# A change to a kernel

A Trainium2 kernel in raw Bass. Each change is traced through the code before it is run; then its result is given, and at the end why.

## The inputs

From the reference program:

~~~python
D_MODEL = 1024
BATCH = 1
SEQ = 128
DEPTH = 2
DEC_BATCH = 1
DEC_SEQ = 256
PAST_LEN = 128
GRID_W = 64
HA = 4
DHA = 64
A_W = HA * 2 * DHA
POOL_WINDOWS = (2, 4, 8, 16)
POOL_G = 4
POOL_GC = 128
POOL_W = POOL_G * POOL_GC
HC = 8
KVC = 2
REPC = HC // KVC
DHC = 64
WINDOW = 128
C_W = HC * DHC
N_BRANCH = 3
BRANCH_W = 512
QBLK = 128
SPLITS = (A_W, A_W, A_W, POOL_W, C_W, KVC * DHC, KVC * DHC)
IN_W = sum(SPLITS)
ROPE_BASE = 10000.0
ROT_HALF = 32
D_FF = 2816
N_EXP = 8
TOP_K = 2
D_FF_E = 1408
N_DENSE = (DEPTH + 1) // 2
N_MOE = DEPTH // 2
EPS = 1e-6
NEG_INF = -1e30
kernel_name = "hybrid_diffusion_prefix_step"
F32 = jnp.float32
_drawn_inputs = setup_inputs
def setup_inputs(seed: int = 0) -> dict:
    key = jax.random.key(seed)
    ks = iter(jax.random.split(key, 40))
    def nrm(shape, scale=1.0):
        return jax.random.normal(next(ks), shape, F32) * scale
    def gain(shape):
        return 1.0 + nrm(shape, 0.05)
    D = D_MODEL
    return {
        "x_prompt": nrm((BATCH, SEQ, D)),
        "x_sample": nrm((DEC_BATCH, DEC_SEQ, D)),
        "cache_diff_k": nrm((DEC_BATCH, DEPTH, PAST_LEN, HA, 2, DHA)),
        "cache_diff_v": nrm((DEC_BATCH, DEPTH, PAST_LEN, HA, 2 * DHA)),
        "cache_win_k": nrm((DEC_BATCH, DEPTH, PAST_LEN, KVC, DHC)),
        "cache_win_v": nrm((DEC_BATCH, DEPTH, PAST_LEN, KVC, DHC)),
        "c": nrm((DEC_BATCH, D)),
        "c_ctx": nrm((D,)),
        "w_ada": nrm((DEPTH, D, 6 * D), 0.5 * D ** -0.5),
        "b_ada": nrm((DEPTH, 6 * D), 0.01),
        "norm1_g": gain((DEPTH, D)),
        "norm2_g": gain((DEPTH, D)),
        "w_in": nrm((DEPTH, D, IN_W), D ** -0.5),
        "w_gate": nrm((DEPTH, D, N_BRANCH * D), D ** -0.5),
        "lam_p": nrm((DEPTH, 4, DHA), 0.1),
        "subln_g": gain((DEPTH, 2 * DHA)),
        "w_pool": nrm((DEPTH, POOL_G, POOL_GC, POOL_GC), POOL_GC ** -0.5),
        "pool_scale": gain((DEPTH, POOL_W)),
        "sink": nrm((DEPTH, HC), 0.5),
        "w_branch": nrm((DEPTH, N_BRANCH, BRANCH_W, D), BRANCH_W ** -0.5),
        "w_out": nrm((DEPTH, D, D), D ** -0.5),
        "w_ff_gate": nrm((N_DENSE, D, D_FF), D ** -0.5),
        "w_ff_up": nrm((N_DENSE, D, D_FF), D ** -0.5),
        "w_ff_down": nrm((N_DENSE, D_FF, D), D_FF ** -0.5),
        "w_router": nrm((N_MOE, D, N_EXP), D ** -0.5),
        "w_ex_gate": nrm((N_MOE, N_EXP, D, D_FF_E), D ** -0.5),
        "w_ex_up": nrm((N_MOE, N_EXP, D, D_FF_E), D ** -0.5),
        "w_ex_down": nrm((N_MOE, N_EXP, D_FF_E, D), D_FF_E ** -0.5),
        "final_g": gain((D,)),
    }
def setup_inputs(seed=0):
    import zlib
    import numpy as np
    out = dict(_drawn_inputs(seed))
    spreads = {}
    factors = {'cache_win_k': 3.122,
     'cache_win_v': 3.073,
     'b_ada': 2.898,
     'subln_g': 4.454,
     'pool_scale': 4.079,
     'sink': 22.681,
     'norm2_g': 2.674}
    for name, (base, spread) in spreads.items():
        noise = np.random.default_rng([zlib.crc32(name.encode()), seed]).standard_normal(out[name].shape)
        drawn = base * np.exp(spread * noise) if base else spread * noise
        out[name] = __import__('jax').numpy.asarray(drawn.astype(out[name].dtype))
    for name, factor in factors.items():
        out[name] = (out[name] * factor).astype(out[name].dtype)
    return out
~~~

## The kernel

This version passes the check below. Parts that the changes do not touch are left out, as marked.

~~~python
import math
from contextlib import ExitStack
import numpy as np
import concourse.bass as bass
from concourse import mybir
F32 = mybir.dt.float32
F32R = mybir.dt.float32r
ALU = mybir.AluOpType
ACT = mybir.ActivationFunctionType
X = mybir.AxisListType.X
P = 128
D = 1024
# ... lines 13 to 95 left out
    before = (q[:, None] < q[None, :]).astype(np.float32)
# ... lines 97 to 104 left out
def prefix_step_kernel(nc, a, outs, const):
    y_prompt, y_sample, new_dk, new_dv, new_wk, new_wv = outs
    ctx = ExitStack()
    with ctx:
# ... lines 109 to 141 left out
        epsc = place("epsc", [1])
# ... lines 143 to 167 left out
        fin = place("fin", [2, BLK])
# ... lines 169 to 243 left out
        init_in, ones_set = sem("init_in"), sem("ones_set")
# ... lines 245 to 452 left out
        def _(pool):
            pool.memset(epsc[:, :], EPS)
            pool.memset(ones[:, :], 1.0).then_inc(ones_set, 1)
# ... lines 456 to 522 left out
        def _(pe):
# ... lines 524 to 918 left out
                    def column(s, ks):
                        w = [x[:, s % RING, :].rearrange("p (w k c) -> p w k c", w=2, k=KD) for x in (whi, wlo)]
                        for j in range(2):
                            for k in ks:
                                mm = mm3(ps[:, 2 * (s % 2) + j, 0:T], [y[:, j, k, :] for y in w],
                                         [y[:, k, :] for y in (hhi, hlo)], k == 0, k == KD - 1)
                        if KD - 1 in ks:
                            mm.then_inc(mm_done, 1)
                    pe.wait_ge(first_ready, 1)
                    for s in range(2):
                        pe.wait_ge(lo_done, u * UNIT + split_count(n0 + s + 1))
                        pe.wait_ge(unit_done, u * 8 + 2 * (s + 1))
                        column(s, (0,))
                    for p in range(4):
                        pe.wait_ge(h_ready, 4 + p + 1)
                        for s in range(2):
                            column(s, (2 * p, 2 * p + 1) if p else (1,))
                    for s in range(2, GU):
                        pe.wait_ge(lo_done, u * UNIT + split_count(n0 + s + 1))
                        pe.wait_ge(hid_done, u * GU + (s - 1))
                        column(s, range(KD))
                    for i, f in enumerate(DOWN):
                        s = GU + i
                        pe.wait_ge(lo_done, u * UNIT + split_count(n0 + s + 1))
                        w = [x[:, s % RING, 0:len(f) * D].rearrange("p (k c) -> p k c", c=D) for x in (whi, wlo)]
                        if i == 0:
                            pe.wait_ge(unit_done, u * 8 + 8)
                        pe.wait_ge(hid_done, u * GU + (f[-1] + 1))
                        if f[-1] < KF - 1:
                            for c, kf in enumerate(f):
                                for m in (4, 5, 6, 7, 2, 3, 0, 1) if kf == 0 else range(KD):
                                    if kf == 0 and m in (2, 0):
                                        pe.wait_ge(hid_done, u * GU + (GU - m // 2))
                                    mm = mm3(ps[:, m, 0:T], [y[:, c, m * P:(m + 1) * P] for y in w],
                                             [y[:, kf, :] for y in (hidhi, hidlo)], kf == 0, False)
                            mm.then_inc(mm_done, 1)
                            continue
                        for m in range(KD):
                            for c, kf in enumerate(f):
                                mm = mm3(ps[:, m, 0:T], [y[:, c, m * P:(m + 1) * P] for y in w],
                                         [y[:, kf, :] for y in (hidhi, hidlo)], False, kf == KF - 1)
                            mm.then_inc(down_m if m < KD - 1 else mm_done, 1)
            pe.wait_ge(const_in, 16)
            pe.wait_ge(init_in, 16 * n_init)
            for l in range(DEPTH):
                n = R_END if l == 0 else R_C
                mm = pe.transpose(ps[:, 6, l * P:l * P + n], vrows[0:n, l, :], ident[0:n, 0:n])
            mm.then_inc(v_tr, 1)
            pe.wait_ge(x_in, 32)
            for b in range(BLK):
                for k in range(KD):
                    mm = pe.transpose(ps[:, 2 * b + k // 4, k % 4 * P:(k % 4 + 1) * P], xtok[:, b, k * P:(k + 1) * P], ident)
                mm.then_inc(x_tr, 1)
            pe.wait_ge(silc_ready, 1)
            pe.wait_ge(pick_ready, 1)
            ada_pair(0)
            ada_end(0, 0)
            pe.wait_ge(x_ev, BLK)
            ada_pair(1)
            ada_end(0, 1)
            pe.wait_ge(ones_set, 1)
            mean_squares(0)
            ada_pair(2)
            ada_end(0, 2)
            for l in range(DEPTH):
                if l:
                    mean_squares(2 * l)
                input_projection(l)
                branch(l, 0)
                attention(l, 0)
                branch(l, 1)
                attention(l, 1)
                branch(l, 2)
                out_projection(l)
                mean_squares(2 * l + 1)
                if l == 0:
                    units()
                else:
                    router()
                    experts()
# ... lines 999 to 1004 stand in the diff
                raw_wait(act, n)
                if last_user(n, of_ada) >= 0:
                    act.wait_ge(mm_done, last_user(n, of_ada) + 1)
                act.activation(whi[:, n % RING, :], raw[:, n % RING, :], copy).then_inc(hi_done, 1)
            def ada_rows(phase):
                act.wait_ge(mm_done, ada_slot(phase, ADA_SLOTS[phase] - 1) + 1)
                act.activation(adarow[:, :], ps[:, 7, 0:256], copy).then_inc(ada_row, 1)
            def ada_group(g):
                bank = (7, 3)[g % 2]
                act.wait_ge(mm_done, 2 * g + 2)
                act.activation(adarow[:, :], ps[:, bank, 0:256], copy).then_inc(ada_row, 1)
                act.wait_ge(ada_turned, g + 1)
                dst = turned[:, 0, 0:2 * KD, :].rearrange("p (i k) v -> p k i v", i=2)[:, 2 * g:2 * g + 2]
                act.activation(dst, ps[:, bank, 256:320].rearrange("p (c i v) -> p c i v", c=2, v=2)[:, :, 0:2, :], copy
                               ).then_inc(ada_read, 1)
            def ada_end(phase):
                a0, a1 = ADA_AT[phase], ADA_AT[phase + 1]
                dst = turned[:, :, :, :].rearrange("p l n v -> p (l n v)")[:, 4 * a0:4 * a1]
                act.wait_ge(ada_turned, ada_turn(phase))
                act.activation(dst.rearrange("p (i c v) -> p c i v", c=2, v=2),
                               ps[:, 7, 256:320].rearrange("p (c i v) -> p c i v", c=2, v=2)[:, :, 0:a1 - a0, :], copy
                               ).then_inc(ada_read, 1)
            def square(m0, m1):
                act.activation(macc[:, m0:m1, :], xT[:, m0:m1, :], ACT.Square).then_inc(sq_done, 1)
            def root(i):
                act.wait_ge(ssq_done, i + 1)
                act.activation(rcol[:, 0, :], ps[:, sum_bank(i):sum_bank(i) + BLK, 0], ACT.Sqrt, scale=1.0 / D, bias=epsc[:, 0:1]).then_inc(rms_done, 1)
            def residual_turned(b):
                act.wait_ge(x2_tr, b + 1)
                act.activation(xtok2[:, b, :], ps[:, 2 * b:2 * b + 2, :].rearrange("p a c -> p (a c)"), copy).then_inc(x2_ev, 1)
            def modulate(i):
                l, which = i // 2, i % 2
                sh = (SH1, SH2)[which]
                for p in range(4):
                    if i == 3 and p in (0, 2):
                        for b in ((0, 1), (2,))[p // 2]:
                            residual_turned(b)
                    if i == 0:
                        if p == 1:
                            ada_group(2)
                        if p == 2:
                            hi(win_slot(0, 1))
                        if p == 3:
                            act.activation(lamp[:, :, :], lamp[:, :, :], ACT.Exp).then_inc(v_ev, 1)
                            ada_group(3)
                        act.wait_ge(mods_ready, p + 1)
                    single = p == 0 and i in (1, 2)
                    if single:
                        act.wait_ge(mod_done, 4 * i + 1)
                        act.activation(hhi[:, 0, :], macc[:, 0, :], copy).then_inc(first_high, 1)
                    act.wait_ge(xn_done, 4 * i + p + 1)
                    k = 2 * p + single
                    for v, t in ((0, slice(P, T)), (1, slice(0, P))):
                        act.activation(macc[:, k, t], macc[:, k, t], ACT.Identity,
                                       scale=amul[:, l, which, k, v:v + 1],
                                       bias=mods[:, l, sh + k, v:v + 1]).then_inc(chain_m, 1)
                    act.wait_ge(chain_m, 8 * i + 2 * p + 2)
                    act.wait_ge(mod_done, 4 * i + p + 1)
                    if i < 3:
                        ch = slice(k, 2 * p + 2)
                        act.activation(hhi[:, ch, :], macc[:, ch, :], copy).then_inc(hf_done, 1)
            def input_evac(l, u):
                out = proj_out(u)
                if u <= KV_C and u:
                    act.wait_ge(tr_done, N_TR * l + 2 * u)
                if u == Q_A and l:
                    act.wait_ge(kv_out, 16 * 4 * l)
                if u == Q_C:
                    act.wait_ge(kv_out, 16 * (4 * l + 1))
                for b in range(BLK):
                    if u == KV_C or b == BLK - 1:
                        act.wait_ge(mm_done, win_slot(l, PROJ_SLOTS[u][-1]) + 1)
                    else:
                        act.wait_ge(proj_block, block_turn(l, u, b))
                    if u == KV_C:
                        act.activation(stage[:, :, 0:P], out[:, :, 0:P], copy).then_inc(win_evac, 1)
                        act.activation(vtok[:, :, 512:640], out[:, :, P:256], copy).then_inc(win_evac, 1)
                        break
                    dst = vtok[:, b, 0:512] if u == V_A else utok[:, b, :] if u == U_B else stage[:, b, :]
                    act.activation(dst, out[:, b, :], copy).then_inc(win_evac, 1)
# ... lines 1085 to 1113 left out
                                   copy).then_inc(tr_evac, 1)
            def pool_copy(l):
                act.wait_ge(pool_mm, l + 1)
                act.activation(pooled[:, :, :], ps[:, 4:8, 0:T], copy).then_inc(pool_ev, 1)
            def pool_out(l):
                act.wait_ge(pooly_mm, l + 1)
                for g in range(4):
                    x = act.activation(oraw[:, g, :], ps[:, 4 + g, 0:T], copy, scale=cols[:, l, R_PS + g:R_PS + g + 1])
                    x.then_inc(chain_p, 1)
                act.wait_ge(chain_p, 4 * (l + 1))
                act.activation(ohi[:, :, :], oraw[:, :, :], copy).then_inc(oh_done, 1)
            def attention(l, kind):
                st0, it0, per, phase = 24 * l + 12 * kind, 36 * l + 12 * kind, 1 + kind, 2 + 2 * l + kind
                def exps(t):
                    p, nk = t % 2, (P if t % 3 == 0 else T)
                    act.wait_ge(nmax_done, st0 + t + 1)
                    if t >= 2:
                        act.wait_ge(tp_done, it0 + per * (t - 1))
                    for m in range(2):
                        x = act.activation(ebuf[:, p, m, 0:nk], ps[:, 2 * p + m, 0:nk], ACT.Exp,
                                           bias=small[:, p, m:m + 1], accum_out=small[:, p, 2 + m:3 + m])
                    if kind == 1:
                        x = act.activation(small[:, p, 6:8], small[:, p, 4:6], ACT.Exp)
                    x.then_inc(e_done, 1)
                def pt_copy(i):
                    act.wait_ge(tp_done, it0 + i + 1)
                    n = it0 + i
                    if n >= 2:
                        act.wait_ge(pv_done, n - 1)
                    nk = P if (i // per) % 3 == 0 else T
                    act.activation(pt[:, n % 2, 0:nk], ps[:, 4 + n % 2, 0:nk], copy).then_inc(pt_evac, 1)
                def o_copy(h):
                    act.wait_ge(pv_done, it0 + 3 * per * (h + 1))
                    act.activation(oraw[:, h, :], ps[:, 6, 0:T], copy).then_inc(o_evac, 1)
                if kind == 0:
                    act.wait_ge(kv_out, 16 * 4 * (l + 1))
                    act.wait_ge(o_ready, 3 * l + 1)
                else:
                    act.wait_ge(o_ready, 3 * l + 2)
                exps(0)
                for t in range(12):
                    if t + 1 < 12:
                        exps(t + 1)
                    if t == 10 and kind == 0:
                        hi(gate_slot(l, 1, 0, 0))
                    for m in range(per):
                        pt_copy(per * t + m)
                        if m == 0 and t % 3 == 0 and t >= 3:
                            o_copy(t // 3 - 1)
                    if t == 10 and kind == 1:
                        ada_rows(phase)
                    if t == 11 and kind == 0:
                        hi(gate_slot(l, 1, 0, 1))
                    if t >= 10 and kind == 1:
                        hi(gate_slot(l, kind + 1, 0, t - 10))
                o_copy(3)
                if kind == 0:
                    ada_rows(phase)
                else:
                    ada_end(phase)
                act.wait_ge(o_evac, 8 * l + 4 * kind + 4)
                if kind == 0:
                    act.activation(osq[:, :, :], oraw[:, :, :], ACT.Square).then_inc(osq_done, 1)
                    ada_end(phase)
                    act.wait_ge(oss_done, l + 1)
                    act.activation(osq[:, 3, :], ps[:, 4, 0:T], ACT.Sqrt, scale=1.0 / P, bias=epsc[:, 0:1]).then_inc(orms_done, 1)
                else:
                    o_high(l, kind)
            def o_high(l, kind):
                if kind == 0:
                    act.wait_ge(on_done, l + 1)
                act.wait_ge(mm_done, branch_slot(l, kind, 1) + 1)
                act.activation(ohi[:, :, :], oraw[:, :, :], copy).then_inc(oh_done, 1)
            def gate_out(l, o, half, j):
                n = gate_slot(l, o, half, j)
                act.wait_ge(mm_done, n + 1)
                i = 6 * l + 2 * o + half
                if i:
                    act.wait_ge(merge_done, i)
                act.activation(gbuf[:, 2 * j:2 * j + 2, :], pair(gate_pair(l, n)), ACT.Tanh, scale=0.5).then_inc(gate_evac, 1)
# ... lines 1194 to 1199 stand in the diff
                        used = len(DOWN[s - GU]) * D if GU <= s < UNIT else SLOT
                        act.activation(whi[:, s % RING, 0:used], raw[:, s % RING, 0:used], copy).then_inc(hi_done, 1)
                    for s in range(UNIT):
                        unit_hi(s + 2)
                        if s < GU:
                            act.wait_ge(mm_done, u * UNIT + (n0 + s + 1))
# ... lines 1206 to 1211 stand in the diff
            def expert_hi(s, q):
                n0, m = UNITS_AT[1], s % E_UNIT
                turn = q * (E_UNIT // MRAW * 16) + 16 * (s // MRAW + 1)
                act.wait_ge(mraw_in[m % MRAW], turn)
                act.wait_ge(mm_done, q * E_UNIT + (n0 + s - RING + 1))
                act.activation(whi[:, m % RING, 0:E_USED[m]], mraw[m % MRAW][:, 0:E_USED[m]], copy).then_inc(hi_done, 1)
            def gathered(n, done):
                act.wait_ge(xg_tr, n)
                act.wait_ge(mm_done, done)
                act.activation(xgh[:, :, :].rearrange("p k c -> p (k c)"), ps[:, 2:4, :].rearrange("p a c -> p (a c)"), copy
# ... lines 1222 to 1227 stand in the diff
                    if s in (2, 6, 10):
                        c = s // 4
                        act.wait_ge(mm_done, q * E_UNIT + (n0 + s))
                        act.wait_ge(val_done, q * 3 + (c + 3))
                        act.activation(esil[:, 0:CHUNKS[c]], ps[:, 2 * (c % 2), 0:CHUNKS[c]], ACT.Silu).then_inc(esil_done, 1)
                    if s in (6, 10, 14):
                        c = (s - 6) // 4
                        act.wait_ge(ht_done, q * 3 + (c + 1))
                        act.activation(ehh[:, 4 * c:4 * c + CHUNKS[c] // P, :].rearrange("p k c -> p (k c)"),
                                       ps[:, 6 + c % 2, 0:CHUNKS[c]], copy).then_inc(ehh_done, 1)
                    if s == 13 and more:
                        gathered(q + 2, q * E_UNIT + (n0 + E_GU))
                act.wait_ge(mm_done, q * E_UNIT + (n0 + E_UNIT))
                act.wait_ge(yd_out, q * 16 + 32)
                act.activation(ysb[:, 0:512], ps[:, 4, :], copy).then_inc(ya_ev, 1)
            def experts():
                act.activation(fin[:, 1, 0:1], epsc[:, :], copy).then_inc(ya_ev, 1)
                act.wait_ge(h2_out, 16)
                gathered(1, UNITS_AT[1])
                act.wait_ge(rt_sub, 1)
                act.activation(rsm[:, :, 8:16], rsm[:, :, 8:16], ACT.Exp).then_inc(rt_exp, 1)
                act.wait_ge(pos_ready, 1)
                last = act.value_load(tasks[0:1, NQ:NQ + 1], min_val=N_EXP - 1, max_val=MAX_TASKS - 1)
                with act.Fori(0, last) as q:
                    expert_task(q, True)
                expert_task(last, False)
                act.activation(fin[:, 1, 0:1], epsc[:, :], ACT.Sqrt)
                for b in range(BLK):
                    act.wait_ge(fin_x, b + 1)
                    act.activation(ysq[:, :], xtok2[:, b, :], ACT.Square, accum_out=fin[:, 0, b:b + 1]).then_inc(fin_sq, 1)
                    act.wait_ge(fin_sq, b + 1)
                    act.activation(fin[:, 1, b:b + 1], fin[:, 0, b:b + 1], ACT.Sqrt, scale=1.0 / D, bias=epsc[:, 0:1]
                                   ).then_inc(fin_std, 1)
            for r, src in ((R_BADA, a["b_ada"]), (R_N1, a["norm1_g"]), (R_N2, a["norm2_g"]), (R_PS, a["pool_scale"]),
                           (R_SUB, a["subln_g"])):
                n = src.shape[1] // P
                act.dma_start(vrows[r:r + n, :, :], src.rearrange("l (r c) -> r l c", c=P)).then_inc(init_in, 16)
            for r, src in ((R_C, a["c"][0]), (R_CTX, a["c_ctx"]), (R_FIN, a["final_g"])):
                n = src.shape[0] // P
                act.dma_start(vrows[r:r + n, 0, :], src.rearrange("(r c) -> r c", c=P)).then_inc(init_in, 16)
            act.dma_start(lamrow[:, :, :].rearrange("p a b c -> p (a b c)"),
                          a["lam_p"].rearrange("(o l) r d -> o (l r d)", o=1).to_broadcast([P, DEPTH * 4 * DHA])
                          ).then_inc(init_in, 16)
            act.dma_start(sinkr[:, :, :].rearrange("p l h -> p (l h)"),
                          a["sink"].rearrange("(o l) h -> o (l h)", o=1).to_broadcast([P, DEPTH * HC])
                          ).then_inc(init_in, 16)
            act.wait_ge(v_tr, 1)
            act.activation(cols[:, 0, :], ps[:, 6, 0:R_END], copy).then_inc(v_ev, 1)
            act.activation(cols[:, 1, 0:R_C], ps[:, 6, P:P + R_C], copy).then_inc(v_ev, 1)
            act.wait_ge(v_ev, 1)
            act.wait_ge(sil_zeroed, 1)
            act.activation(sil32[:, :, 30:32].rearrange("p k v -> p v k"), cols[:, 0, R_C:R_FIN].rearrange("p (v k) -> p v k", v=2),
                           ACT.Silu).then_inc(silc_ready, 1)
            for b in range(BLK):
                act.wait_ge(x_tr, b + 1)
                act.activation(xT[:, :, b * P:(b + 1) * P],
                               ps[:, 2 * b:2 * b + 2, :].rearrange("p a (k t) -> p (a k) t", t=P), copy).then_inc(x_ev, 1)
# ... lines 1285 to 1290 stand in the diff
            root(0)
            act.wait_ge(lam_sums, 1)
            for l in range(DEPTH):
                b0 = BASE[l]
                if l:
                    root(2 * l)
                modulate(2 * l)
                for u, slots in enumerate(PROJ_SLOTS):
                    if l:
                        hi(win_slot(l, slots[0] + 2))
                    if 1 <= u <= V_A:
                        for ti in (2 * u - 2, 2 * u - 1):
                            turned_evac(l, ti)
                    if l == 0 and len(slots) == 2:
                        hi(win_slot(l, slots[0] + 2))
                    if l == 0 and u == U_B:
                        ada_rows(1)
                        ada_end(1)
                    if l and len(slots) == 2:
                        hi(win_slot(l, slots[1] + 2))
                    input_evac(l, u)
                    if l == 0:
                        hi(win_slot(l, slots[-1] + 2))
                pool_copy(l)
                for o in range(3):
                    if o:
                        attention(l, o - 1)
                    for half in range(2):
                        for j in range(2):
                            n = gate_slot(l, o, half, j)
                            hi(n + 2)
                            if (o, half, j) == (0, 0, 1):
                                pool_out(l)
                            if (o, half, j) == (1, 0, 1):
                                o_high(l, 0)
                            gate_out(l, o, half, j)
                        hi(branch_slot(l, o, half) + 2)
                for half in range(2):
                    k = slice(4 * half, 4 * half + 4)
                    act.wait_ge(mm_done, gate_slot(l, 2, 1, 1) + 1)
                    act.wait_ge(merge_done, 6 * l + 5 + half)
                    act.activation(hhi[:, k, :], macc[:, k, :], copy, scale=0.5).then_inc(mh_done, 1)
                for j in range(4):
                    if l == 1 and j == 2:
                        act.wait_ge(g2_tr, 1)
                        act.activation(adarow[0:KD, :], ps[0:KD, 7, 0:2 * P], copy).then_inc(g2_ready, 1)
                    if l == 1 and j >= 2:
                        expert_hi(j - 2, 0)
                    else:
                        hi(out_slot(l, j + 2))
# ... lines 1341 to 1346 stand in the diff
                root(2 * l + 1)
                modulate(2 * l + 1)
                if l == 0:
                    units()
                else:
                    act.wait_ge(rt_rows, 1)
                    act.activation(lrow[:, :], ps[:, 7, 0:T], copy).then_inc(lrow_ready, 1)
                    for b in range(BLK):
                        act.wait_ge(h2_tr, b + 1)
                        act.activation(h2tok[:, b, :], ps[:, 2 * b:2 * b + 2, :].rearrange("p a c -> p (a c)"), copy
                                       ).then_inc(h2_ev, 1)
                    act.wait_ge(h2_ev, BLK)
                    act.dma_start(h2d.rearrange("(b p) d -> p b d", p=P), h2tok[:, :, :]).then_inc(h2_out, 16)
                    experts()
            act.wait_ge(kv_out, 16 * 4 * DEPTH)
        @block.vector
        def _(dve):
            count = [0]
            def link(ins):
                count[0] += 1
                ins.then_inc(chain_v, 1)
                dve.wait_ge(chain_v, count[0])
            def lo(n):
                if n in of_ada:
                    return
                dve.wait_ge(hi_done, split_count(n + 1))
                dve.tensor_tensor(wlo[:, n % RING, :], raw[:, n % RING, :], whi[:, n % RING, :].bitcast(F32),
                                  ALU.subtract).then_inc(lo_done, 1)
            def first_sum(base):
                dve.wait_ge(sq_done, base + 2)
                link(dve.tensor_tensor(ssum[:, :, :], macc[:, 0:2, :], macc[:, 2:4, :], ALU.add))
            def second_sum(base):
                dve.wait_ge(sq_done, base + 3)
                link(dve.tensor_tensor(ssum[:, :, :], ssum[:, :, :], macc[:, 4:6, :], ALU.add))
                dve.tensor_tensor(ssum[:, 0, :], ssum[:, 0, :], ssum[:, 1, :], ALU.add).then_inc(sqs_done, 1)
            def reciprocal_root(i):
                dve.wait_ge(rms_done, i + 1)
                dve.reciprocal(rcol[:, 1, :], rcol[:, 0, :]).then_inc(rstd_ready, 1)
            def scaled(i, p):
                dve.wait_ge(rms_bc, i + 1)
                ch = slice(2 * p, 2 * p + 2)
                dve.tensor_tensor(macc[:, ch, :], xT[:, ch, :], ps[:, 6, 0:T].unsqueeze(1).to_broadcast([P, 2, T]),
                                  ALU.mult).then_inc(xn_done, 1)
            def shifted(i, p):
                l, which, k = i // 2, i % 2, 2 * p + 1
                dve.wait_ge(xn_done, 4 * i + p + 1)
                for v, t in ((0, slice(P, T)), (1, slice(0, P))):
                    x = dve.tensor_scalar(macc[:, k, t], macc[:, k, t], amul[:, l, which, k, v:v + 1],
                                          mods[:, l, (SH1, SH2)[which] + k, v:v + 1], ALU.mult, ALU.add)
                x.then_inc(mod_done, 1)
            def first_channel(i):
                l, which = i // 2, i % 2
                dve.wait_ge(rms_bc, i + 1)
                link(dve.tensor_tensor(macc[:, 0, :], xT[:, 0, :], ps[:, 6, 0:T], ALU.mult))
                for v, t in ((0, slice(P, T)), (1, slice(0, P))):
                    x = dve.tensor_scalar(macc[:, 0, t], macc[:, 0, t], amul[:, l, which, 0, v:v + 1],
                                          mods[:, l, (SH1, SH2)[which], v:v + 1], ALU.mult, ALU.add)
                x.then_inc(mod_done, 1)
                dve.tensor_tensor(macc[:, 1, :], xT[:, 1, :], ps[:, 6, 0:T], ALU.mult).then_inc(xn_done, 1)
                dve.wait_ge(first_high, i)
                dve.tensor_tensor(hlo[:, 0, :], macc[:, 0, :], hhi[:, 0, :].bitcast(F32), ALU.subtract).then_inc(first_ready, 1)
            def h_low(i, p):
                k = slice(2 * p + (p == 0 and i in (1, 2)), 2 * p + 2)
                dve.wait_ge(hf_done, 4 * i + p + 1)
                dve.tensor_tensor(hlo[:, k, :], macc[:, k, :], hhi[:, k, :].bitcast(F32), ALU.subtract).then_inc(h_ready, 1)
            def normalise(i):
                for p in range(4):
                    if p == 0 and i in (1, 2):
                        first_channel(i)
                        continue
                    scaled(i, p)
                    shifted(i, p)
                    if i < 3 and p:
                        h_low(i, p - 1)
                if i < 3:
                    h_low(i, 3)
            def modulations(l, c0, c1, norms, read):
                dve.wait_ge(ada_read, read)
                b = cols[:, l, R_BADA + c0:R_BADA + c1].unsqueeze(2).to_broadcast([P, c1 - c0, 2])
                m = mods[:, l, c0:c1]
# ... lines 1427 to 1585 left out
            def router():
# ... lines 1587 to 1643 left out
                dve.memset(fin[:, 0, 0:1], 0.0).then_inc(val_done, 3)
                dve.memset(fin[:, 0, 1:2], 0.0).then_inc(ehid_done, 3)
                dve.memset(fin[:, 0, 2:3], 0.0).then_inc(yv_ev, 1)
# ... lines 1647 to 1710 left out
            def experts():
# ... lines 1712 to 1720 left out
                def scaled(b):
                    dve.wait_ge(fin_std, b + 1)
                    link(dve.reciprocal(fin[:, 1, b:b + 1], fin[:, 1, b:b + 1]))
                    dve.scalar_tensor_tensor(xtok2[:, b, :], xtok2[:, b, :], fin[:, 1, b:b + 1], rows[:, 2, :],
# ... lines 1725 to 1857 left out
~~~

## The check

Each version is built for the chip and then run in the instruction-level simulator with its race detector on. The run must end, and the outputs must be finite and agree with the reference within bounds. A version can fail by a data race, a semaphore race, a deadlock, NaN or inf, wrong values, a read of memory that it has not written, or a refusal by the build. The simulator fills memory that was never written with NaN and refuses most reads of bytes that still belong to an earlier tile. The race detector takes semaphore waits and drains, with what follows from them, as order. Queue order serves between TensorE's matmuls and transposes, except in the row-tile case below; on another engine it does not order a compute instruction's write after an earlier compute instruction's read, whatever the distance. It also counts as data races, when nothing orders them, two engines on one PSUM bank and 32-partition quadrant, reads included; two matmuls from different row tiles of one tiling mode into one bank and quadrant; and two Pool instructions in which different Q7 cores both read or both write the same 16 partitions, the cores being counted from each operand's start partition. A wait on an engine's compute instruction covers its earlier compute instructions. Most reads of SBUF or PSUM bytes last written under another tensor's name are refused, padding included.

## Change 1, to the kernel above

~~~diff
--- before.py
+++ after.py
@@ -999,6 +999,8 @@
         @block.scalar
         def _(act):
             copy = ACT.Copy
+            def table(f):
+                act.activation(fin[:, 1, 1:2], epsc[:, :], f)
             def hi(n):
                 if n in of_ada:
                     return
@@ -1194,6 +1196,7 @@
             def units():
                 n0 = UNITS_AT[0]
                 with act.Fori(0, N_HALF) as u:
+                    table(ACT.Silu)
                     def unit_hi(s):
                         act.wait_ge(raw_in[s % RING], u * (32 * UNIT // RING) + 32 * raw_turn(n0 + s))
                         act.wait_ge(mm_done, u * UNIT + (n0 + s - RING + 1))
@@ -1206,6 +1209,7 @@
                             if s >= 2:
                                 act.wait_ge(hid_done, u * GU + (s - 1))
                             act.activation(sil[:, s % 2, :], ps[:, 2 * (s % 2), 0:T], ACT.Silu).then_inc(sil_done, 1)
+                    table(ACT.Sqrt)
                     for m0, m1 in ((0, 2), (2, 4), (4, 6), (6, 7), (7, 8)):
                         act.wait_ge(unit_done, u * 8 + (8 + m1))
                         square(m0, m1)
@@ -1222,6 +1226,7 @@
                                ).then_inc(xgh_done, 1)
             def expert_task(q, more):
                 n0 = UNITS_AT[1]
+                table(ACT.Silu)
                 for s in range(E_UNIT):
                     if more or s + 2 < E_UNIT:
                         expert_hi(s + 2, q)
@@ -1285,6 +1290,8 @@
             act.wait_ge(x_ev, BLK)
             for m0, m1 in ((0, 2), (2, 4), (4, 6), (6, 7), (7, 8)):
                 square(m0, m1)
+            act.wait_ge(ones_set, 1)
+            table(ACT.Sqrt)
             ada_group(0)
             ada_group(1)
             hi(win_slot(0, 0))
@@ -1341,6 +1348,7 @@
                     if j:
                         act.wait_ge(res_done, 8 * l + 2 * j)
                         square(2 * j - 2, 2 * j)
+                table(ACT.Sqrt)
                 for m in (6, 7):
                     act.wait_ge(res_done, 8 * l + m + 1)
                     square(m, m + 1)
~~~

### Trace

1. The hunks in order.
   - The first adds `table(f)`, a ScalarE activation from `epsc[:, :]` to `fin[:, 1, 1:2]`, with no increment.
   - The second puts `table(ACT.Silu)` at the top of each `Fori(0, N_HALF)` trip.
   - The third puts `table(ACT.Sqrt)` before the five squares of each trip.
   - The fourth puts `table(ACT.Silu)` at the head of `expert_task`.
   - The fifth adds `act.wait_ge(ones_set, 1)` and `table(ACT.Sqrt)` before `ada_group(0)`.
   - The sixth adds `table(ACT.Sqrt)` before the squares of chunks 6 and 7 in each layer.
   - No PSUM bank is touched.

2. Operand legality. `epsc = place("epsc", [1])` gives one column per partition, and `fin = place("fin", [2, BLK])` makes `1:2` one column of the second row. BLK is 3, from T = 384 tokens. Both operands are SBUF, one element wide, and the passing kernel already issues the same form: `act.activation(fin[:, 1, 0:1], epsc[:, :], ACT.Sqrt)`. Silu and Sqrt are both already used in this kernel. Scale and bias take their defaults, so values near 1e-6 give finite results. The build has nothing new to object to.

3. Is `epsc` written before the first table read? Pool runs `pool.memset(epsc[:, :], EPS)` and then `pool.memset(ones[:, :], 1.0).then_inc(ones_set, 1)`. A wait on the second memset covers the first. The added `act.wait_ge(ones_set, 1)` stands directly before the first `table` call, and every later call follows it on ACT. That orders the read.

4. Can that wait hang or race? The two memsets open the Pool body with no wait printed before them. The only printed increment of `ones_set` is 1, and PE already waits for the same value. ACT arrives there after `x_ev`, and Pool needs nothing from ACT. Its count cannot stall.

5. Who else touches `fin[:, 1, 1:2]`? The DVE memsets name `fin[:, 0, 0:1]`, `fin[:, 0, 1:2]` and `fin[:, 0, 2:3]`, all in row 0. The start of `experts()` writes `fin[:, 1, 0:1]`. Only the final block b = 1 writes column 1 of row 1, and DVE then takes its reciprocal. The b = 1 write follows `act.wait_ge(fin_sq, 2)`, an increment by an ACT instruction later than every table call, so those are complete. No table call comes after it. The stored junk cannot reach an output.

6. Do the dummy writes collide with each other?
   - From the init Sqrt to the layer 0 Sqrt, `ada_group(0)` increments `ada_row` and waits `ada_turned`, and later `chain_m` waits cover all earlier ACT work.
   - From the layer 0 Sqrt to the Silu at u = 0, `modulate(1)` waits `chain_m`, raised by ACT itself.
   - Inside u = 0, at s = 2 ACT waits `hid_done` >= 1, work that follows `sil_done` of s = 0, which is after the Silu dummy; the last s carries on from there. The Sqrt dummy is then ordered.

7. The tight pair is Sqrt in trip u and Silu in trip u + 1. Between them stand five squares, with waits on `unit_done` from 8u + 10 up to 8u + 16. The printed lines do not show whether DVE raises 8u + 16 after a `sq_done` wait such as `first_sum`; those DVE lines are left out. Nothing reads the column between the two, so no write follows a read. Both writes go down one ScalarE queue, which the Trainium skill's tensor page describes as strict FIFO. The stated detector rule lets queue order serve between TensorE's matmuls and transposes, and this is a write after a write on ScalarE, so it needs a wait or a drain, with what follows from them. A small doubt remains here, with no demonstrated failure.

8. The last unit trip to layer 1: `root(2)` waits `ssq_done`, which depends on the squares issued after that Sqrt. For experts at q = 0, the Silu follows `rt_exp`-era work, and `act.wait_ge(pos_ready, 1)` comes before it. In a trip, `ht_done` and `val_done` waits depend on `esil_done` raised after the dummy, so q and q + 1 are separated, and so is the `last` call after the loop.

9. Do neighbours lose anything? No wait was removed and no increment was added, so counts of `sq_done`, `hi_done` and `sil_done` are unchanged. The table call before the squares reads only `epsc`, so `macc` and `xT` ordering is unaffected. `epsc` is never rewritten in the printed lines.

10. Does `fin` share bytes with another buffer early in the run? The body of `place` is left out. The printed form is a named placement like that of `epsc`, and no printed line shows an overlay. Nothing can be followed further.

11. Weighing: the new read of `epsc` is the riskiest access with a definite answer, and it is closed by `act.wait_ge(ones_set, 1)`. The cross-trip rewrite of one scratch column, and the unseen placement of `fin`, are the leftover risks, and the first would show as a data race. The forecast is that the check passes.

Verdict before the run: it passes the check (chance of passing: 82 in 100).

### Result

The version passed the check. It also gave the right result on a Trainium2 chip.

## Why change 1 passed

A near version failed with a data race:

~~~text
RaceCondition: Single-core race (core 0)
READ(epsc_64) without proper synchronization with prior op WRITE(epsc_64) which is Pool instruction #5, but this READ is only synchronized with Pool instructions through #4.
Prior Instruction I-979 :  PL Memset out=[dt.float32@epsc_64_set:[[1, 128], [1, 1]]] mode=Const constant=897988541 
Current Instruction I-7366 : ACT Activation out=[dt.float32@fin_90_set+4:[[6, 128], [1, 1]]] in=[dt.float32@epsc_64_set:[[1, 128], [1, 1]], 0, 1, 0] func=ActivationFunctionType.Sqrt 
~~~

From that version to this one:

~~~diff
--- before.py
+++ after.py
@@ -1291,4 +1291,5 @@
             for m0, m1 in ((0, 2), (2, 4), (4, 6), (6, 7), (7, 8)):
                 square(m0, m1)
+            act.wait_ge(ones_set, 1)
             table(ACT.Sqrt)
             ada_group(0)
~~~

The place most likely to break is the earliest `table(ACT.Sqrt)`, just before `ada_group(0)`. It reads `epsc`, which Pool fills with `pool.memset(epsc[:, :], EPS)`. The added `act.wait_ge(ones_set, 1)` closes this. The increment sits on the next Pool instruction, `pool.memset(ones[:, :], 1.0).then_inc(ones_set, 1)`, and by the check's rule a wait on an engine's compute instruction covers its earlier compute instructions.

The near version differs only by lacking that wait. Its message names the memset of `epsc_64`, I-979, as Pool #5. The reader, I-7366, is a Sqrt activation into `fin_90_set+4`, which is `fin[:, 1, 1:2]`, and ACT was synchronised with Pool only through #4.

Before the change, the earliest printed `epsc` reader was `root(0)`. It waits on `ssq_done`, which likely comes from `mean_squares(0)`, and PE issues that after `pe.wait_ge(ones_set, 1)`. The new read stands ahead of that chain.

The scratch column does no harm. The memsets of `fin` touch row 0, and the final loop overwrites row 1, column 1 at b = 1 before DVE takes its reciprocal.

The trace in hindsight. The forecast was right. Step 3 decided it: the wait on the second memset covers the `epsc` memset, exactly the pair in the near version's message. Step 7 credits the strict FIFO queue to the Trainium skill's tensor page; the tensor page states it. The recounts hold: BLK is 3, `unit_done` targets run from 8u + 10 to 8u + 16, and `hid_done` is 1 at s = 2, u = 0. Steps 6 to 8 lean partly on DVE and PE lines left out, and step 10 on the unseen `place`. The pass settles, for the checker, step 7's doubt about rewriting the column across trips and step 10's doubt about an overlay. The correct chip result agrees, without proving those orders.

To carry over. When a dummy activation is added early to preload a table, check that its engine already waits for whoever fills its input; a later reader of the same bytes may be protected only by a chain that the new read precedes.
